# A change to a kernel

A Trainium2 kernel in Tile. Each change is traced through the code before it is run; then its result is given, and at the end why.

## The inputs

From the reference program:

~~~python
D_MODEL = 1024
BATCH = 1
SEQ = 1024
DEPTH = 2
N_HEADS = D_MODEL // 128
QK_NOPE_DIM = 64
QK_ROPE_DIM = 32
QK_HEAD_DIM = QK_NOPE_DIM + QK_ROPE_DIM
V_HEAD_DIM = 64
ATTN_WIDTH = N_HEADS * V_HEAD_DIM
Q_LORA_RANK = D_MODEL // 4
KV_LORA_RANK = D_MODEL // 4
ROPE_THETA = 10000.0
Q_BLOCK = 128
FOURIER_WIDTH = D_MODEL // 2
FOURIER_GROUP_DIM = 128
N_FOURIER_GROUPS = FOURIER_WIDTH // FOURIER_GROUP_DIM
N_BRANCHES = 2
NORM_EPS = 1e-6
IN_WIDTH = (Q_LORA_RANK + KV_LORA_RANK + QK_ROPE_DIM + ATTN_WIDTH
            + 2 * FOURIER_WIDTH + N_BRANCHES * D_MODEL)
DEPTH_2 = 1
D_MIX = D_MODEL
ATT_HEADS = 8
ATT_HEAD_DIM = 64
ATT_WIDTH = ATT_HEADS * ATT_HEAD_DIM
KV_LATENT = 128
IDX_HEADS = 8
IDX_DIM = 32
TOPK_MAX = 256
SSM_WIDTH = D_MIX - ATT_WIDTH
GROUP_CH = 16
N_GROUPS = SSM_WIDTH // GROUP_CH
STATE = 64
DT_MIN = 0.001
DT_MAX = 0.1
LN_EPS = 1e-5
RMS_EPS = 1e-6
DEEPNORM_ALPHA = (2 * DEPTH_2) ** 0.25
DEEPNORM_BETA = (8 * DEPTH_2) ** -0.25
def setup_inputs(seed=0):
    out = dict(first_inputs(seed))
    for name, value in second_inputs(seed + 1).items():
        if name != "x":
            out[name + "_2"] = value
    return out
def setup_inputs(seed=0):
    import zlib
    import numpy as np
    out = dict(_drawn_inputs(seed))
    spreads = {}
    factors = {'norm_g': 4.479,
     'q_latent_g': 8.0,
     'kv_latent_g': 8.0,
     'w_uq': 3.597,
     'w_ukv': 3.25,
     'q_head_g': 8.0,
     'k_head_g': 8.0,
     'w_attn_proj': 3.245,
     'b_merge': 8.0,
     'kv_norm_g_2': 8.0,
     'w_uk_2': 3.288,
     'w_uv_2': 2.678,
     'log_dt_2': 64.0,
     'a_re_2': 64.0,
     'a_im_2': 64.0,
     'b_re_2': 64.0,
     'b_im_2': 64.0,
     'c_re_2': 64.0,
     'c_im_2': 64.0,
     'b_glu_2': 64.0,
     'ln_b_2': 5.699}
    for name, (base, spread) in spreads.items():
        noise = np.random.default_rng([zlib.crc32(name.encode()), seed]).standard_normal(out[name].shape)
        drawn = base * np.exp(spread * noise) if base else spread * noise
        out[name] = __import__('jax').numpy.asarray(drawn.astype(out[name].dtype))
    for name, factor in factors.items():
        out[name] = (out[name] * factor).astype(out[name].dtype)
    return out
~~~

## The kernel

This version passes the check below. Parts that the changes do not touch are left out, as marked.

~~~python
import math
from contextlib import ExitStack
import numpy as np
import concourse.bass as bass
import concourse.tile as tile
from concourse import mybir
from concourse._compat import with_exitstack
from concourse.masks import make_identity
F32 = mybir.dt.float32
F32R = mybir.dt.float32r
I32 = mybir.dt.int32
AF = mybir.ActivationFunctionType
OP = mybir.AluOpType
AX = mybir.AxisListType
S = 1024
D = 1024
NT = 8
# ... lines 18 to 25 stand in the diff
    return b.astype(np.uint32).view(np.float32)
C_HI, C_LO, C_CF, C_SF, C_COS, C_SIN, C_ALT, C_END = 0, 2048, 4096, 4224, 4352, 4608, 4864, 5120
def shape_tables():
# ... lines 29 to 31 left out
    for fn, odd in ((np.cos, 0), (np.cos, 1), (np.sin, 0), (np.sin, 1)):
        ph = (t[:, None] * (2 * r[None, :] + odd)) % 1024
        kinds.append(fn(2 * np.pi * ph / 1024).astype(np.float32))
# ... lines 35 to 48 left out
    alt = np.broadcast_to(np.where(np.arange(256) % 2 == 0, 1.0, -1.0).astype(np.float32), (128, 256))
    return np.ascontiguousarray(np.concatenate([hi, lo, cf, sf, cos2, sin2, alt], 1), np.float32)
class Weights:
# ... lines 52 to 57 left out
    def add(self, *subs):
        self.chunks.append(subs)
    def load(self, upto):
        k = self.k
        while self.loaded < min(upto, len(self.chunks)):
            n = self.loaded
            self.raw[n] = []
            for shape, dmas in self.chunks[n]:
                t = k.raw([128] + list(shape), F32, "wraw")
                for dst, src in dmas:
                    k.nc.sync.dma_start(dst(t), src)
                self.raw[n].append(t)
            self.loaded += 1
    def split(self, upto):
        k = self.k
        while self.cut < min(upto, len(self.chunks)):
# ... lines 74 to 76 left out
            for t in self.raw.pop(n):
                hi = k.s(list(t.shape), F32R, "whi")
                lo = k.s(list(t.shape), F32R, "wlo")
                k.nc.vector.tensor_copy(hi, t)
                k.nc.vector.tensor_tensor(lo, t, hi.bitcast(F32), op=OP.subtract)
                self.parts[n].append((hi, lo))
# ... lines 83 to 91 left out
class Kernel:
    def __init__(self, ctx, tc, a, out):
# ... lines 94 to 96 left out
        self.cp = e(tc.tile_pool(name="consts", bufs=1))
        self.wp = e(tc.tile_pool(name="work", bufs=1))
        self.pp = e(tc.tile_pool(name="psum", bufs=1, space=bass.MemoryType.PSUM))
        self.dp = e(tc.tile_pool(name="spill", bufs=1, space=bass.MemoryType.DRAM))
        self.n = 0
        self.W = Weights(self)
    def nm(self, name):
        self.n += 1
# ... lines 105 to 110 stand in the diff
        return self.wp.tile(shape, dt, tag="sm", bufs=24, name=self.nm(name))
    def c(self, shape, dt=F32, name="c"):
        return self.cp.tile(shape, dt, name=self.nm(name))
    def A(self, shape, dt=F32):
        return self.pp.tile(shape, dt, tag="A", bufs=2, name=self.nm("pA"))
    def B(self, shape, dt=F32):
        return self.pp.tile(shape, dt, tag="B", bufs=4, name=self.nm("pB"))
    def dram(self, shape, name):
        return self.dp.tile(shape, F32, name=self.nm(name))
    def rstd(self, ss, n, inv, eps):
# ... lines 121 to 123 left out
        nc.gpsimd.tensor_scalar(q, ss, inv, eps, op0=OP.mult, op1=OP.add)
        y = self.sm(sh)
        nc.vector.tensor_scalar(y.bitcast(I32), q.bitcast(I32), -0.5, float(0x5F3759DF), op0=OP.mult, op1=OP.add)
        for _ in range(3):
# ... lines 128 to 136 left out
    def split_ps(self, hi, lo, ps):
        self.nc.scalar.activation(hi, ps, AF.Copy)
        self.nc.vector.tensor_tensor(lo, ps, hi.bitcast(F32), op=OP.subtract)
    def mm3(self, ps, terms, first=True, last=True):
        mm = []
        for sh, sl, mh, ml in terms:
            mm += [(sh, mh), (sh, ml), (sl, mh)]
        for i, (st, mv) in enumerate(mm):
            self.nc.tensor.matmul(ps, st, mv, start=first and i == 0, stop=last and i == len(mm) - 1)
    def setup(self):
# ... lines 147 to 153 left out
        nc.scalar.dma_start(self.cf, tb[:, C_CF:C_COS])
        self.rope = self.c([128, 2, 8, 32])
# ... lines 156 to 162 stand in the diff
        for name, ap, n in (("b_merge", a["b_merge"].rearrange("l b (f p) -> (l b f) p", p=128), 32),):
            nc.scalar.dma_start(rows[at:at + n, :], ap)
            self.col[name] = at
            at += n
        for name, n in (("b_glu_2", 8), ("d_skip_2", 4)):
            ap = a[name].rearrange("l (f p) -> (l f) p", p=128) if name == "b_glu_2" else \
                a[name].rearrange("l (f g) c -> (l f) (g c)", f=4)
            nc.scalar.dma_start(rows[at:at + n, :], ap)
            self.col[name] = at
            at += n
        for name in ("q_head_g", "k_head_g"):
            nc.scalar.dma_start(rows[at:at + 2, 0:64], a[name][:, 0:64])
# ... lines 175 to 177 left out
        ps = self.B([128, 64])
        nc.tensor.transpose(ps, rows, self.ident[:64, :64])
# ... lines 180 to 189 stand in the diff
        nc.vector.memset(self.cap, 3e38)
        nc.gpsimd.affine_select(self.cap, self.cap, pattern=[[-1, 128]], compare_op=OP.is_ge, fill=-3e38, base=0, channel_multiplier=1)
        self.cmask = self.c([128, 256])
        nc.vector.memset(self.cmask, 0.0)
        nc.gpsimd.affine_select(self.cmask[:, 128:256], self.cmask[:, 128:256], pattern=[[-1, 128]], compare_op=OP.is_ge,
# ... lines 195 to 201 stand in the diff
    def column(self, name, i, n=128):
        j = self.col[name] + i
        return self.cols[:n, j:j + 1]
    def wsub(self, src, k0, nk, c0, nc_):
        ap = src.rearrange("(k p) n -> p k n", p=128)[:, k0:k0 + nk, c0:c0 + nc_]
        return ([nk, nc_], [(lambda t: t, ap)])
    def wsub2(self, src, k0, nk, c0, c1):
        v = src.rearrange("(k p) n -> p k n", p=128)
        return ([nk, 2, 128], [(lambda t, j=j: t[:, :, j, :], v[:, k0:k0 + nk, c:c + 128])
                               for j, c in enumerate((c0, c1))])
    def layer_weights(self, l):
# ... lines 213 to 225 left out
        for _ in range(2):
            for c in range(4):
                W.add(self.wsub(a["w_out"][l], 0, 4, 256 * c, 256), self.wsub(a["w_out"][l], 4, 4, 256 * c, 256))
    def act_tiles(self, name):
        return [[[None, None] for _ in range(2)] for _ in range(4)]
# ... lines 231 to 233 left out
    def hT_at(self, T, kt, tok0, n):
        half, o = divmod(tok0, 512)
        hi, lo = T[kt // 2][half]
        return hi[:, kt % 2, o:o + n], lo[:, kt % 2, o:o + n]
# ... lines 238 to 251 stand in the diff
        half = pair // 2
        if pair % 2 == 0:
            self.new_half(T, half, name)
        o = 256 * (pair % 2)
        for p in range(4):
            ps = self.B([128, 2, 256])
            for k in range(2):
                for j in range(2):
                    kt = 2 * p + k
                    nc.tensor.transpose(ps[:, k, 128 * j:128 * j + 128], hs[j][:, 128 * kt:128 * kt + 128], self.ident)
            hi, lo = T[p][half]
            self.split_ps(hi[:, :, o:o + 256], lo[:, :, o:o + 256], ps)
    def fm(self, T, parts, c0, half):
        ps = self.B([128, 512])
        terms = []
        kt = 0
        for hi, lo in parts:
            for k in range(hi.shape[1]):
                mh, ml = self.hT_at(T, kt, 512 * half, 512)
                terms.append((hi[:, k, c0:c0 + 128], lo[:, k, c0:c0 + 128], mh, ml))
                kt += 1
        self.mm3(ps, terms)
        return ps
    def tm(self, ps, T, parts, tok0, c0=None, n=None):
        terms = []
        kt = 0
        for hi, lo in parts:
            for k in range(hi.shape[1]):
                sh, sl = self.hT_at(T, kt, tok0, 128)
                terms.append((sh, sl, hi[:, k, :], lo[:, k, :]))
                kt += 1
        self.mm3(ps, terms)
    def stage_p1(self, l, T):
        nc = self.nc
        wq = self.W.get()
        self.W.ahead()
# ... lines 288 to 295 stand in the diff
            cn = []
            for j in range(4):
# ... lines 298 to 304 stand in the diff
        def trans(pair, cn):
            half, o = pair // 2, 256 * (pair % 2)
# ... lines 307 to 316 left out
        for half in range(2):
            ss = self.sm([128, 4, 2])
# ... lines 319 to 335 stand in the diff
            for p in pend:
                trans(*p)
            pend = post(half, cs, ss)
        self.p1_tail = lambda: [trans(*p) for p in pend]
    def rope_tables(self, l):
        nc, a = self.nc, self.a
        out = {}
        for name, f in (("q_head_g", DK ** -0.5), ("k_head_g", 1.0)):
            g = self.sm([128, 64])
# ... lines 345 to 351 stand in the diff
                                               op0=OP.mult, op1=OP.mult)
            out[name[0]] = t
        return out
    def stage_fourier(self, l, T):
        nc = self.nc
        tabs = []
        for base in (C_HI, C_LO):
            row = []
            for j in range(2):
# ... lines 361 to 363 left out
                row.append(t)
            tabs.append(row)
# ... lines 366 to 369 left out
        def dft(g, yh, yl, sp, zs):
            p1 = self.B([128, 512])
            p2 = self.B([128, 512])
            for ps, kinds in ((p1, (0, 1)), (p2, (2, 3))):
                for i, kind in enumerate(kinds):
# ... lines 375 to 384 stand in the diff
            nc.vector.tensor_tensor(f[:, 1:512:2], p1[:, 256:512], p2s[:, 256:512], op=OP.subtract)
            nc.vector.tensor_tensor(f[:, 1022:512:-2], p1e[:, 1:256], p2s[:, 1:256], op=OP.add)
            nc.vector.tensor_tensor(f[:, 1023:512:-2], p1[:, 256:512], p2s[:, 256:512], op=OP.add)
            nc.vector.tensor_copy(f[:, 512:513], sp[:, 1:2])
            G = self.s([128, 1024], F32, "G")
            nc.vector.tensor_tensor(G, f, zs, op=OP.mult)
            d = self.dram([128, 1024], "Gd")
            nc.sync.dma_start(d, G)
            self.Gd.append(d)
        for g in range(4):
            parts = [(h.rearrange("p k a b -> p k (a b)"), lo.rearrange("p k a b -> p k (a b)")) for h, lo in self.W.get()]
            u = self.s([128, 1024], F32, "u")
            for half in range(2):
                ps = self.fm(T, parts, 0, half)
                nc.scalar.activation(u[:, 512 * half:512 * half + 512], ps, AF.Copy)
# ... lines 400 to 404 left out
            nc.vector.tensor_tensor(upm[:, 1, 1:512], u[:, 1:512], rev, op=OP.subtract)
            fo = self.s([128, 4, 256], F32, "fold")
            pv, mv = upm[:, 0], upm[:, 1]
            nc.vector.tensor_tensor(fo[:, 0, 0:1], u[:, 0:1], u[:, 512:513], op=OP.add)
            nc.vector.tensor_tensor(fo[:, 1, 0:1], u[:, 0:1], u[:, 512:513], op=OP.subtract)
            nc.vector.memset(fo[:, 2:4, 0:1], 0.0)
            nc.vector.tensor_tensor(fo[:, 0, 1:256], pv[:, 1:256], pv[:, 511:256:-1], op=OP.add)
# ... lines 412 to 424 stand in the diff
                nc.scalar.activation(z, ps, AF.Sigmoid)
                nc.vector.tensor_tensor(z, ps, z, op=OP.mult)
# ... lines 427 to 431 left out
            for tt in range(2):
                for kind in range(4):
                    nc.tensor.matmul(py[:, tt, kind, :], fo[:, kind, 128 * tt:128 * tt + 128],
# ... lines 435 to 439 left out
            nc.scalar.activation(sp, px[:, 0:3], AF.Copy)
# ... lines 441 to 443 left out
            pend.append((g, yh, yl, sp, zs))
        self.fourier_tail = lambda: dft(*pend.pop())
    def stage_gates(self, l, T, extra=None):
        nc = self.nc
        self.Za, self.Gate = [], []
        for i in range(10):
            parts = self.W.get()
            for j in range(2):
# ... lines 452 to 467 left out
                nc.sync.dma_start(d, o)
                (self.Za if i < 2 else self.Gate).append(d)
# ... lines 470 to 477 stand in the diff
        nc.vector.tensor_tensor(tmp[:, :, 16:32], self.kpe[:, :, 0:16], sk[:, :, 16:32], op=OP.mult)
        nc.vector.tensor_tensor(kr, kr, tmp, op=OP.add)
# ... lines 480 to 483 left out
        def gemm_kv(t):
# ... lines 485 to 487 left out
            for n in range(2):
                self.mm3(ps[:, 512 * n:512 * n + 512],
# ... lines 490 to 501 stand in the diff
        def fin_kv():
            s2 = self.sm([128, 8, 8])
            nc.gpsimd.tensor_tensor(s2, ssv, self.ssk[:, :, None].to_broadcast([128, 8, 8]), op=OP.add)
            rr = self.rstd(s2, [8, 8], 1.0 / DK, 1e-6)
            for t in range(NT):
# ... lines 507 to 509 left out
                nc.gpsimd.tensor_tensor(k[:, :, 64:96], kr[:, t:t + 1, :].to_broadcast([128, 8, 32]),
                                        r.to_broadcast([128, 8, 32]), op=OP.mult)
        def gemm_q(t):
            hi, lo = self.cqT[t // 4]
            o = 128 * (t % 4)
            ps = self.A([128, 2, 512])
            for n in range(2):
# ... lines 517 to 524 stand in the diff
            nc.vector.tensor_reduce(ssq[t // 4][:, t % 4], sq, axis=AX.X, op=OP.add)
        def fin_q(half):
            rr = self.rstd(ssq[half], [4, 8], 1.0 / DK, 1e-6)
            for t in range(4 * half, 4 * half + 4):
                q = self.q[t]
                r = rr[:, t % 4, :, None]
# ... lines 531 to 537 stand in the diff
                p.tensor_tensor(q[:, :, 64:96], q[:, :, 64:96], cq, op=OP.mult)
                p.tensor_tensor(q[:, :, 64:96], q[:, :, 64:96], tm, op=OP.add)
        ssv = self.sm([128, 8, 8])
        ssq = [self.sm([128, 4, 8]) for _ in range(2)]
        for t in range(NT):
# ... lines 543 to 548 left out
    def stage_attention(self, l):
# ... lines 550 to 553 left out
        def head_t(h, what, half):
            src, g = (self.q, gq) if what == "q" else (self.k, gk)
# ... lines 556 to 559 left out
            for j in range(4):
                nc.tensor.transpose(ps[:96, 128 * j:128 * j + 128], src[4 * half + j][:, h, :], self.ident)
            sl = slice(512 * half, 512 * half + 512)
            nc.scalar.activation(hi[:, sl], ps[:96, :], AF.Copy, scale=g)
            nc.vector.scalar_tensor_tensor(lo[:, sl], ps[:96, :], g, hi[:, sl].bitcast(F32), op0=OP.mult, op1=OP.subtract)
# ... lines 565 to 575 stand in the diff
            qh, ql = qk[h, "q"]
            kh, kl = qk[h, "k"]
            ps = self.A([128, 1024])
            c = slice(128 * qt, 128 * qt + 128)
# ... lines 580 to 582 left out
            nm = self.sm([128, 1])
            nc.vector.tensor_reduce(nm, ps, axis=AX.X, op=OP.max, negate=True)
            p = self.s([128, 1024], F32, "p")
            nc.scalar.activation(p, ps, AF.Exp, bias=nm, accum_out=self.rs[h // 2][:, qt, h % 2:h % 2 + 1])
            st[h, qt] = p
        pt = {}
        def trans(h, qt):
            p = st.pop((h, qt))
            if qt % 2 == 0:
                pt[h, qt // 2] = [(self.s([128, 4, 256], F32R, "pth"), self.s([128, 4, 256], F32R, "ptl")) for _ in range(2)]
            o = 128 * (qt % 2)
            for j in range(2):
                ps = self.B([128, 4, 128])
                for i in range(4):
                    kt = 4 * j + i
                    nc.tensor.transpose(ps[:, i, :], p[:, 128 * kt:128 * kt + 128], self.ident)
                hi, lo = pt[h, qt // 2][j]
                self.split_ps(hi[:, :, o:o + 128], lo[:, :, o:o + 128], ps)
        def pv(h, qp):
            ps = self.B([128, 256])
            tiles = pt.pop((h, qp))
            for kt in range(8):
                hi, lo = tiles[kt // 4]
                v = vh[h // 2][kt // 4][:, kt % 4, h % 2, :]
                mm = [(ps, v, hi), (ps[0:64, :], v[:, 0:64], lo)]
# ... lines 608 to 614 stand in the diff
        def pair_end(hp):
            rec = self.sm([128, 8, 2])
            nc.vector.reciprocal(rec, self.rs[hp])
# ... lines 618 to 620 left out
            nc.sync.dma_start(za, self.Za[hp])
            return lambda: pair_fin(hp, wide, za)
        def pair_fin(hp, wide, za):
            o = self.o[hp]
# ... lines 625 to 632 left out
            if hp == 3:
                self.Oz.append(o)
# ... lines 635 to 637 left out
            self.Oz.append(d)
# ... lines 639 to 643 left out
        steps = [(h, qt) for h in range(8) for qt in range(8)]
        ends = []
        for i in range(len(steps) + 4):
            if i < len(steps):
                h, qt = steps[i]
                if qt == 0 and h % 2 == 0:
                    self.rs[h // 2] = self.sm([128, 8, 2])
                    self.o[h // 2] = self.s([128, 1024], F32, "o")
                score(h, qt)
            if 1 <= i <= len(steps):
                trans(*steps[i - 1])
            if i < len(steps):
                h, qt = steps[i]
                if h < 7 and 2 <= qt <= 5:
                    what, half = [("k", 0), ("k", 1), ("q", 0), ("q", 1)][qt - 2]
                    head_t(h + 1, what, half)
                if h % 2 == 1 and qt == 6 and h < 7:
                    pair_v(h // 2 + 1)
                if h == 7 and qt % 2 == 1:
                    self.G.append(self.load_split(self.Gd[qt // 2], "G"))
            if i >= 3 and i % 2 == 1 and (i - 3) < len(steps):
                h, qt = steps[i - 3]
                pv(h, qt // 2)
                if h % 2 == 1 and qt // 2 == 3:
                    ends.append((i + 2, pair_end(h // 2)))
# ... lines 669 to 674 left out
    def split_sb(self, r, name):
        hi = self.s([128, 1024], F32R, name + "h")
        lo = self.s([128, 1024], F32R, name + "l")
        self.nc.scalar.activation(hi, r, AF.Copy)
        self.nc.vector.tensor_tensor(lo, r, hi.bitcast(F32), op=OP.subtract)
# ... lines 680 to 710 left out
    def stage_out(self, l, M, nxt):
# ... lines 712 to 714 left out
        for half in range(2):
            xs = []
# ... lines 717 to 743 left out
        self.ng = self.s([128, 1024], F32, "ng")
        self.bcast(self.ng, self.a["norm_g"][l], 1024)
    def first(self):
        T = self.act_tiles("h")
        self.x_src = [self.a["x"][0][128 * t:128 * t + 128, :] for t in range(NT)]
        xs = []
# ... lines 750 to 760 left out
    def layer(self, l, T, last):
# ... lines 762 to 771 left out
        def nxt(pair, xs):
            hs = list(xs) if last else self.norm_a(l + 1, xs)
# ... lines 774 to 784 left out
        for _ in range(2):
# ... lines 786 to 811 left out
    def s5_params(self):
# ... lines 813 to 820 left out
        ps = self.B([128, 3, 16])
# ... lines 822 to 856 left out
        self.rho = self.c([128, 16])
# ... lines 858 to 860 left out
        v.tensor_tensor(self.rho, m4, m4, op=OP.mult)
# ... lines 862 to 899 left out
        for i, name in enumerate(("c_re_2", "c_im_2")):
            cr = self.raw([128, 2, 2, 64], F32, "s5c")
            src = a[name][0].rearrange("(h a b) c p -> h b a c p", h=2, b=2)
# ... lines 903 to 914 left out
    def s5_quarter(self, Q, eng):
# ... lines 916 to 919 left out
        tmp = self.s([128, 2, 4, 8, 16], F32, "s5t")
# ... lines 921 to 934 left out
        tv = tmp.rearrange("p a g s c -> p a g (s c)")
# ... lines 936 to 943 left out
        def pe():
            vt = self.s([128, 2, 4, 128], F32, "Vt")
            for i in range(2):
# ... lines 947 to 949 left out
                nc.scalar.activation(vt[:, i], ps, AF.Copy)
# ... lines 951 to 960 left out
            nc.scalar.activation(K[:, :, 7:15, :], ps, AF.Copy)
# ... lines 962 to 974 left out
    def stage_index(self, T):
        nc = self.nc
        wp = self.W.get()
# ... lines 978 to 980 left out
        craw = self.s([128, 8, 128], F32, "craw")
        ss = self.sm([128, 8])
# ... lines 983 to 985 left out
        def post(t, qs, ks):
# ... lines 987 to 989 left out
            if t >= 2:
                q = self.s([96, 8, 128], F32R, "qiT")
                nc.scalar.activation(q, ps.bitcast(F32), AF.Copy)
                self.qiT.append(q)
            kst.append(ks)
# ... lines 995 to 997 left out
                    nc.tensor.transpose(pk[:, j, :], kst[t - 3 + j], self.identr)
                nc.vector.tensor_copy(self.kiT[:, 128 * (t - 3):128 * t + 128], pk.rearrange("p a b -> p (a b)").bitcast(F32))
# ... lines 1000 to 1007 stand in the diff
                nc.scalar.activation(qs[:, :, o:o + 32], pq, AF.Copy, scale=sc)
            nc.vector.scalar_tensor_tensor(qs[:, :, 64:96], pq, sc, qs[:, :, 0:32].bitcast(F32), op0=OP.mult, op1=OP.subtract)
            ks = self.s([128, 96], F32R, "ks")
            for o in (0, 64):
                nc.scalar.activation(ks[:, o:o + 32], ps[:, 384:416], AF.Copy)
            nc.vector.tensor_tensor(ks[:, 32:64], ps[:, 384:416], ks[:, 0:32].bitcast(F32), op=OP.subtract)
            nc.scalar.activation(self.wi[:, t, :], ps[:, 416:424], AF.Copy, scale=8.0 ** -0.5)
            pend.append((t, qs, ks))
# ... lines 1016 to 1020 left out
        r = self.rstd(ss, 8, 1.0 / 128, 1e-6)
        cn = self.s([128, 8, 128], F32, "cn")
        for t in range(NT):
            nc.vector.scalar_tensor_tensor(cn[:, t, :], craw[:, t, :], r[:, t:t + 1], self.kvg, op0=OP.mult, op1=OP.mult)
        self.ctok = (self.s([128, 8, 128], F32R, "ch"), self.s([128, 8, 128], F32R, "cl"))
        nc.scalar.activation(self.ctok[0], cn, AF.Copy)
        nc.vector.tensor_tensor(self.ctok[1], cn, self.ctok[0].bitcast(F32), op=OP.subtract)
# ... lines 1028 to 1035 left out
    def chunks(w):
        out, o = [], 0
        while o < w:
            n = min(512, w - o)
            out.append((o, max(n, 256)))
            o += 512
        return out
    def stage_scores(self):
# ... lines 1044 to 1046 left out
        for j in range(2, NT):
            w = 128 * (j + 1)
            acc = self.s([128, w], F32, "score")
            for h in range(8):
# ... lines 1051 to 1056 left out
                if h == 0:
                    nc.vector.tensor_scalar(acc, r, wv, None, op0=OP.mult)
                else:
                    nc.vector.scalar_tensor_tensor(acc, r, wv, acc, op0=OP.mult, op1=OP.add)
            nc.vector.tensor_tensor(acc[:, w - 128:w], acc[:, w - 128:w], cap, op=OP.min)
            self.sc[j] = acc
    def topk(self):
        nc = self.nc
        v = nc.vector
        js = list(range(2, NT))
# ... lines 1067 to 1070 left out
        for i, j in enumerate(js):
            w = 128 * (j + 1)
            v.tensor_scalar(scr[:, :w], sc[j], 0.0, None, op0=OP.is_ge, op1=OP.add, accum_out=cnt[:, i:i + 1])
# ... lines 1074 to 1087 left out
        for bit in range(30, -1, -1):
            tr, c, take = self.sm([128, n], I32), self.sm([128, n]), self.sm([128, n], I32)
            v.tensor_scalar(tr, val, 1 << bit, None, op0=OP.bitwise_or)
            for i, j in enumerate(js):
                w = 128 * (j + 1)
                v.tensor_scalar(scr[:, :w], sc[j], tr.bitcast(F32)[:, i:i + 1], None, op0=OP.is_ge, op1=OP.add,
                                accum_out=c[:, i:i + 1])
# ... lines 1095 to 1118 left out
    def stage_proj2(self, T, tick):
        nc = self.nc
        self.Ud, self.Qd, self.Ad, self.Sd = [], [], [], []
        for i in range(8):
            parts = self.W.get()
            for j in range(2):
# ... lines 1125 to 1127 left out
                for half in range(2):
                    ps = self.fm(T, parts, 128 * j, half)
                    if kind == 0:
                        ov = o.rearrange("p (s k) -> p k s", s=8)[:, 64 * half:64 * half + 64, :]
                        nc.scalar.activation(ov, ps.rearrange("p (k s) -> p k s", s=8), AF.Copy)
                    elif kind == 1:
                        nc.scalar.activation(o[:, 512 * half:512 * half + 512], ps, AF.Copy)
# ... lines 1135 to 1143 left out
                (self.Ud, self.Qd, self.Ad, self.Sd)[kind].append(d)
    def stage_s5(self, tick):
# ... lines 1146 to 1148 left out
        def front(Q):
# ... lines 1150 to 1154 left out
            W = st["W"] = self.s([128, 8, 8, 16], F32, "Wl")
# ... lines 1156 to 1163 left out
        def vgemm(st):
# ... lines 1165 to 1172 left out
            nc.scalar.activation(v, ps.rearrange("p i g k -> p i (g k)"), AF.Copy)
            st["vv"] = v
        def scan(st, Q):
            v = st["vv"]
# ... lines 1177 to 1183 stand in the diff
            pool.tensor_tensor(a, v, ec[0], op=OP.mult)
            pool.tensor_tensor(b, v, ec[1], op=OP.mult)
            w = self.s([128, 2, 512], F32, "w5")
            pool.tensor_tensor(w[:, 0], a[:, 0], b[:, 1], op=OP.add)
            pool.tensor_tensor(w[:, 1], a[:, 1], b[:, 0], op=OP.subtract)
# ... lines 1189 to 1196 left out
            pool.tensor_tensor(X[:, 0, :, 1:128], av[:, 0, :, 0:127], bv[:, 1, :, 0:127], op=OP.subtract)
# ... lines 1198 to 1201 left out
        def out(st, Q):
# ... lines 1203 to 1213 left out
            nc.scalar.activation(y.rearrange("p (a b) k -> p b a k", b=2), ps, AF.Copy)
# ... lines 1215 to 1218 left out
            self.Yd.append(d)
# ... lines 1220 to 1231 left out
        for f in range(4):
# ... lines 1233 to 1237 left out
            ys.append(s)
            tick(2)
        for s in ys:
            nc.scalar.activation(s, s, AF.Gelu_apprx_tanh)
            hi, lo = self.s([128, 1024], F32R, "Yh"), self.s([128, 1024], F32R, "Yl")
            nc.scalar.activation(hi, s, AF.Copy)
            nc.vector.tensor_tensor(lo, s, hi.bitcast(F32), op=OP.subtract)
            Y.append((hi, lo))
            tick(1)
        self.Md = [None] * 8
        for i in range(4):
# ... lines 1249 to 1253 left out
            for half in range(2):
# ... lines 1255 to 1257 left out
                for b in (1, 0):
                    ps = self.B([128, 4, 128])
                    self.mm3(ps.rearrange("p s k -> p (s k)"),
# ... lines 1261 to 1267 stand in the diff
                    tick(1.5)
                nc.vector.scalar_tensor_tensor(ov[:, :, nat], pss[1], self.column("b_glu_2", i), g, op0=OP.add, op1=OP.mult)
# ... lines 1270 to 1273 left out
    def stage_dsa(self):
# ... lines 1275 to 1281 left out
        ps = self.B([128, 4, 128])
        for i in range(4):
            nc.tensor.transpose(ps[:, i, :], uk[:, 2 * i:2 * i + 2, :].rearrange("p h d -> p (h d)"), self.ident)
        for b in range(2):
            sl = slice(64 * b, 64 * b + 64)
            hv, lv = (w.rearrange("p (i b) c -> p i b c", b=2)[sl, :, b, :] for w in wz)
            nc.scalar.activation(hv, ps[sl], AF.Copy)
            nc.vector.tensor_tensor(lv, ps[sl], hv.bitcast(F32), op=OP.subtract)
# ... lines 1290 to 1292 left out
        nc.scalar.activation(wv[:, :, 0:64], uv, AF.Copy)
        nc.vector.tensor_tensor(wv[:, :, 64:128], uv, wv[:, :, 0:64].bitcast(F32), op=OP.subtract)
# ... lines 1295 to 1309 left out
        def score(h, j):
# ... lines 1311 to 1316 left out
            mx, nm = self.sm([128, 1]), self.sm([128, 1])
            p = self.s([128, w], F32, "p")
            mask = self.sc[j] if j >= 2 else self.cmask[:, 128 - 128 * j:256]
            nc.vector.tensor_tensor_reduce(p, ps[:, :w], mask, op0=OP.add, op1=OP.max, scale=1.0, scalar=-3e38, accum_out=mx)
            nc.gpsimd.tensor_scalar(nm, mx, -0.125, 0.0, op0=OP.mult, op1=OP.add)
            nc.scalar.activation(p, p, AF.Exp, bias=nm, scale=0.125, accum_out=rs[h // 2][:, j, h % 2:h % 2 + 1])
            st[h, j] = p
        def trans(h, j):
            p = st.pop((h, j))
            if j % 2 == 0:
# ... lines 1327 to 1329 left out
                i, kt = divmod(j + 1, 4)
                for t in pt[h, j // 2][i]:
                    nc.gpsimd.memset(t[:, kt, 0:128].bitcast(F32), 0.0)
            o = 128 * (j % 2)
            for i in range((j + 4) // 4):
                n = min(4, j + 1 - 4 * i)
                ps = self.B([128, n, 128])
                for k in range(n):
                    kt = 4 * i + k
                    nc.tensor.transpose(ps[:, k, :], p[:, 128 * kt:128 * kt + 128], self.ident)
                hi, lo = pt[h, j // 2][i]
                self.split_ps(hi[:, 0:n, o:o + 128], lo[:, 0:n, o:o + 128], ps)
        def pv(h, jp):
# ... lines 1343 to 1345 left out
            self.mm3(ps, [(ch[:, kt, :], cl[:, kt, :], tiles[kt // 4][0][:, kt % 4, :], tiles[kt // 4][1][:, kt % 4, :])
                          for kt in range(nk)])
# ... lines 1348 to 1351 left out
        def values(h):
            hi, lo = ol.pop(h)
            b = 64 * (h % 2)
            for half in range(2):
                sl = slice(512 * half, 512 * half + 512)
# ... lines 1357 to 1363 stand in the diff
            rec = self.sm([128, 8, 2])
            nc.vector.reciprocal(rec, rs[hp])
# ... lines 1366 to 1368 left out
            nc.sync.dma_start(ga, self.Ad[hp])
            def fin():
                o = o_[hp]
# ... lines 1372 to 1381 left out
                self.Md[hp] = d
# ... lines 1383 to 1386 left out
        for i in range(len(steps) + 5):
# ... lines 1388 to 1397 left out
            if i >= 3 and i % 2 == 1 and i - 3 < len(steps):
                h3, j3 = steps[i - 3]
                pv(h3, j3 // 2)
                if j3 // 2 == 3:
                    later.append((i + 1, lambda h=h3: values(h)))
                    if h3 % 2 == 1:
                        def end(hp=h3 // 2, at=i + 3):
                            later.append((at, pair_end(hp)))
                        later.append((i + 1, end))
# ... lines 1407 to 1410 left out
    def stage_final(self):
# ... lines 1412 to 1415 left out
        self.bcast(lg, self.a["ln_g_2"][0], 1024)
        self.bcast(lb, self.a["ln_b_2"][0], 1024)
        for half in range(2):
            xs = []
            sums = [self.sm([128, 4]) for _ in range(4)]
            for j in range(4):
                x = self.s([128, 1024], F32, "x")
                nc.sync.dma_start(x, self.x_src[4 * half + j])
                xs.append(x)
            for c in range(4):
                parts = self.W.get()
                for j in range(4):
# ... lines 1428 to 1430 left out
                    for k in range(8):
                        wh, wl = parts[k // 4]
                        terms.append((M[k][0][:, 128 * t:128 * t + 128], M[k][1][:, 128 * t:128 * t + 128],
                                      wh[:, k % 4, :], wl[:, k % 4, :]))
                    self.mm3(ps, terms)
                    xc = xs[j][:, 256 * c:256 * c + 256]
                    nc.vector.scalar_tensor_tensor(xc, xc, alpha, ps, op0=OP.mult, op1=OP.add, accum_out=sums[j][:, c:c + 1])
                    if j == 0:
                        self.W.ahead()
                    if c == 3:
                        x = xs[j]
                        mu, var = self.sm([128, 1]), self.sm([128, 1])
# ... lines 1443 to 1449 stand in the diff
                        nc.sync.dma_start(self.out[0][128 * t:128 * t + 128, :], x)
    def block2(self, T):
# ... lines 1452 to 1465 left out
        for _ in gen:
# ... lines 1467 to 1469 left out
    def run(self):
        for l in range(LAYERS):
            self.layer_weights(l)
        self.block2_weights()
        T = self.first()
        for l in range(LAYERS):
            T = self.layer(l, T, l == LAYERS - 1)
# ... lines 1477 to 1482 left out
_INS = ["x", "norm_g", "w_in", "q_latent_g", "kv_latent_g", "w_uq", "w_ukv", "q_head_g", "k_head_g", "w_attn_proj",
        "w_fourier_proj", "b_merge", "w_out", "w_in_2", "kv_norm_g_2", "w_uk_2", "w_uv_2", "log_dt_2", "a_re_2", "a_im_2",
        "b_re_2", "b_im_2", "c_re_2", "c_im_2", "d_skip_2", "w_glu_2", "b_glu_2", "w_out_2", "ln_g_2", "ln_b_2"]
def kernel(**inputs):
# ... lines 1487 to 1493 left out
    for name in _INS + ["tables"]:
        a = shape_tables() if name == "tables" else _np.ascontiguousarray(inputs[name])
        arrays[f"in_{name}_dram"] = a
        args[name] = nc.dram_tensor(f"in_{name}_dram", a.shape, _mybir.dt.from_np(a.dtype), kind="ExternalInput").ap()
# ... lines 1498 to 1502 left out
~~~

## The check

Each version is built for the chip and then run in the instruction-level simulator with its race detector on. The run must end, and the outputs must be finite and agree with the reference within bounds. A version can fail by a data race, a semaphore race, a deadlock, NaN or inf, wrong values, a read of memory that it has not written, or a refusal by the build. The simulator fills memory that was never written with NaN and refuses most reads of bytes that still belong to an earlier tile. Tile gives a tile its slot at its first write; tiles of one tag take their slots in the order in which the code first writes them, while other ready work may be reordered; a deadlock over slots is found when the kernel is built.

## Change 1, to the kernel above

~~~diff
--- before.py
+++ after.py
@@ -18,8 +18,9 @@
 H = 8
 DK = 96
 LAYERS = 2
-NSLOT = 40
+NSLOT = 39
 NRAW = 6
+NMID = 7
 def _round12(a):
     b = np.ascontiguousarray(a, np.float32).view(np.uint32).astype(np.uint64)
     b = ((b + 0x7FF + ((b >> 12) & 1)) >> 12) << 12
@@ -105,6 +106,8 @@
         return f"{name}_{self.n}"
     def s(self, shape, dt=F32, name="s"):
         return self.wp.tile(shape, dt, tag="s", bufs=NSLOT, name=self.nm(name))
+    def m(self, shape, dt=F32, name="m"):
+        return self.wp.tile(shape, dt, tag="m", bufs=NMID, name=self.nm(name))
     def raw(self, shape, dt=F32, name="raw"):
         return self.wp.tile(shape, dt, tag="raw", bufs=NRAW, name=self.nm(name))
     def sm(self, shape, dt=F32, name="sm"):
@@ -156,7 +159,7 @@
         nc.scalar.dma_start(self.rope, tb[:, C_COS:C_ALT].rearrange("p (a t d) -> p a t d", a=2, t=8))
         self.alt = self.c([128, 256])
         nc.scalar.dma_start(self.alt, tb[:, C_ALT:C_END])
-        rows = self.c([64, 128])
+        rows = self.s([64, 128], F32, "rows")
         nc.vector.memset(rows, 1.0)
         self.col = {}
         at = 0
@@ -180,10 +183,6 @@
         nc.scalar.activation(self.cols, ps, AF.Copy)
         i = self.col["q_head_g"]
         nc.vector.tensor_scalar(self.cols[:64, i:i + 2], self.cols[:64, i:i + 2], DK ** -0.5, None, op0=OP.mult)
-        self.latg = self.c([128, LAYERS, 512])
-        for l in range(LAYERS):
-            for j, name in enumerate(("q_latent_g", "kv_latent_g")):
-                self.bcast(self.latg[:, l, 256 * j:256 * j + 256], a[name][l], 256)
         self.kvg = self.c([128, 128])
         self.bcast(self.kvg, a["kv_norm_g_2"][0], 128)
         self.cap = self.c([128, 128])
@@ -195,7 +194,6 @@
                                 fill=-1e30, base=0, channel_multiplier=1)
         self.rank = self.c([128, 6])
         nc.gpsimd.iota(self.rank, pattern=[[128, 6]], base=2, channel_multiplier=1, allow_small_or_imprecise_dtypes=True)
-        self.junk = self.c([128, 1024], mybir.dt.bfloat16)
         self.hT = None
     def bcast(self, dst, vec, n):
         self.nc.scalar.dma_start(dst, bass.AP(tensor=vec.tensor, offset=vec.offset, ap=[[0, 128], [1, n]]))
@@ -238,14 +236,12 @@
     def norm_a(self, l, xs):
         nc = self.nc
         ss = self.sm([128, 2])
+        hs = [self.s([128, 1024], F32, "h") for _ in xs]
         for j, x in enumerate(xs):
-            nc.scalar.activation(self.junk, x, AF.Square, accum_out=ss[:, j:j + 1])
+            nc.scalar.activation(hs[j], x, AF.Square, accum_out=ss[:, j:j + 1])
         r = self.rstd(ss, 2, 1.0 / D, 1e-6)
-        hs = []
         for j, x in enumerate(xs):
-            h = self.s([128, 1024], F32, "h")
-            nc.vector.scalar_tensor_tensor(h, x, r[:, j:j + 1], self.ng, op0=OP.mult, op1=OP.mult)
-            hs.append(h)
+            nc.vector.scalar_tensor_tensor(hs[j], x, r[:, j:j + 1], self.ng, op0=OP.mult, op1=OP.mult)
         return hs
     def to_features(self, T, pair, hs, name):
         nc = self.nc
@@ -288,8 +284,11 @@
         wkv = self.W.get()
         self.cqT = [None, None]
         self.ckvT = [None, None]
-        self.kpe = self.s([128, 8, 32], F32, "kpe")
-        ssk = self.ssk = self.s([128, 8], F32, "ssk")
+        self.kpe = self.m([128, 8, 32], F32, "kpe")
+        latg = self.m([128, 512], F32, "latg")
+        for j, name in enumerate(("q_latent_g", "kv_latent_g")):
+            self.bcast(latg[:, 256 * j:256 * j + 256], self.a[name][l], 256)
+        ssk = self.ssk = self.sm([128, 8])
         pend = []
         def post(half, cs, ss):
             r = self.rstd(ss, [4, 2], 1.0 / 256, 1e-6)
@@ -298,7 +297,7 @@
                 c = cs[j]
                 for b in range(2):
                     sl = slice(256 * b, 256 * b + 256)
-                    nc.vector.scalar_tensor_tensor(c[:, sl], c[:, sl], r[:, j, b:b + 1], self.latg[:, l, sl],
+                    nc.vector.scalar_tensor_tensor(c[:, sl], c[:, sl], r[:, j, b:b + 1], latg[:, sl],
                                                    op0=OP.mult, op1=OP.mult)
                 cn.append(c)
             return [(2 * half, cn[0:2]), (2 * half + 1, cn[2:4])]
@@ -319,17 +318,17 @@
             cs = []
             for j in range(4):
                 t = 4 * half + j
-                c = self.s([128, 512], F32, "c")
+                c = self.m([128, 512], F32, "c")
                 p1 = self.B([128, 256])
                 self.tm(p1, T, wq, 128 * t)
+                nc.scalar.activation(c[:, 0:256], p1, AF.Square, accum_out=ss[:, j, 0:1])
                 nc.scalar.activation(c[:, 0:256], p1, AF.Copy)
-                nc.scalar.activation(self.junk[:, :256], p1, AF.Square, accum_out=ss[:, j, 0:1])
                 p2 = self.B([128, 288])
                 self.tm(p2, T, wkv, 128 * t)
+                nc.scalar.activation(c[:, 256:512], p2[:, 0:256], AF.Square, accum_out=ss[:, j, 1:2])
                 nc.scalar.activation(c[:, 256:512], p2[:, 0:256], AF.Copy)
+                nc.scalar.activation(self.kpe[:, t, :], p2[:, 256:288], AF.Square, accum_out=ssk[:, t:t + 1])
                 nc.scalar.activation(self.kpe[:, t, :], p2[:, 256:288], AF.Copy)
-                nc.scalar.activation(self.junk[:, :256], p2[:, 0:256], AF.Square, accum_out=ss[:, j, 1:2])
-                nc.scalar.activation(self.junk[:, :32], p2[:, 256:288], AF.Square, accum_out=ssk[:, t:t + 1])
                 cs.append(c)
             if half == 0:
                 self.W.ahead()
@@ -345,7 +344,7 @@
             v = a[name][l]
             for o, lo, n in ((0, 64, 32), (32, 80, 16), (48, 64, 16)):
                 self.nc.scalar.dma_start(g[:, o:o + n], bass.AP(tensor=v.tensor, offset=v.offset + lo, ap=[[0, 128], [1, n]]))
-            t = self.s([128, 2, 8, 32], F32, "rope")
+            t = self.m([128, 2, 8, 32], F32, "rope")
             for j in range(2):
                 nc.vector.scalar_tensor_tensor(t[:, j], self.rope[:, j], f,
                                                g[:, None, 32 * j:32 * j + 32].to_broadcast([128, 8, 32]),
@@ -375,10 +374,10 @@
                     self.mm3(ps[:, 256 * i:256 * i + 256],
                              [(yh[:, tt, kind, :], yl[:, tt, kind, :], tab(0, kind, tt), tab(1, kind, tt))
                               for tt in range(2)])
-            p2s = self.s([128, 512], F32, "p2s")
+            p2s = self.m([128, 512], F32, "p2s")
             nc.scalar.activation(p2s[:, 0:256], p2[:, 0:256], AF.Copy)
             nc.vector.scalar_tensor_tensor(p2s[:, 256:512], self.alt, sp[:, 2:3], p2[:, 256:512], op0=OP.mult, op1=OP.add)
-            p1e = self.s([128, 256], F32, "p1e")
+            p1e = self.m([128, 256], F32, "p1e")
             nc.vector.scalar_tensor_tensor(p1e, self.alt, sp[:, 0:1], p1[:, 0:256], op0=OP.mult, op1=OP.add)
             f = self.s([128, 1024], F32, "f")
             nc.vector.tensor_tensor(f[:, 0:512:2], p1e, p2s[:, 0:256], op=OP.subtract)
@@ -412,13 +411,13 @@
             nc.vector.tensor_tensor(fo[:, 1, 1:256], pv[:, 1:256], pv[:, 511:256:-1], op=OP.subtract)
             nc.vector.tensor_tensor(fo[:, 2, 1:256], mv[:, 1:256], mv[:, 511:256:-1], op=OP.subtract)
             nc.vector.tensor_tensor(fo[:, 3, 1:256], mv[:, 1:256], mv[:, 511:256:-1], op=OP.add)
+            zs = self.s([128, 1024], F32, "zs")
             v = self.sm([128, 3])
             acc = self.sm([128, 1])
-            nc.vector.scalar_tensor_tensor(self.junk[:, :256], fo[:, 0, :], 1.0, self.alt, op0=OP.mult, op1=OP.mult, accum_out=acc)
+            nc.vector.scalar_tensor_tensor(zs[:, 0:256], fo[:, 0, :], 1.0, self.alt, op0=OP.mult, op1=OP.mult, accum_out=acc)
             nc.vector.tensor_copy(v[:, 0:1], pv[:, 256:257])
             nc.vector.tensor_tensor(v[:, 1:2], acc, pv[:, 256:257], op=OP.add)
             nc.vector.tensor_copy(v[:, 2:3], mv[:, 256:257])
-            zs = self.s([128, 1024], F32, "zs")
             for half in range(2):
                 ps = self.fm(T, parts, 128, half)
                 z = zs[:, 512 * half:512 * half + 512]
@@ -470,8 +469,8 @@
     def stage_qkv(self, l):
         nc = self.nc
         tabs = self.rope_tables(l)
-        kr = self.s([128, 8, 32], F32, "kr")
-        tmp = self.s([128, 8, 32], F32, "krt")
+        kr = self.m([128, 8, 32], F32, "kr")
+        tmp = self.m([128, 8, 32], F32, "krt")
         ck, sk = tabs["k"][:, 0], tabs["k"][:, 1]
         nc.vector.tensor_tensor(kr, self.kpe, ck, op=OP.mult)
         nc.vector.tensor_tensor(tmp[:, :, 0:16], self.kpe[:, :, 16:32], sk[:, :, 0:16], op=OP.mult)
@@ -490,12 +489,14 @@
                          [(hi[:, k, o:o + 128], lo[:, k, o:o + 128], wkv[k][0][:, 0, 512 * n:512 * n + 512],
                            wkv[k][1][:, 0, 512 * n:512 * n + 512]) for k in range(2)])
             pv = ps.rearrange("p (h d) -> p h d", h=8)
-            k = self.s([128, 8, 96], F32, "k")
+            kt, qt = self.s([128, 1024], F32, "k"), self.s([128, 1024], F32, "q")
+            k, q = (x[:, 0:768].rearrange("p (h d) -> p h d", h=8) for x in (kt, qt))
             self.k.append(k)
+            self.q.append(q)
+            self.v.append([x[:, 768:1024].rearrange("p (h d) -> p h d", h=4) for x in (kt, qt)])
             nc.scalar.activation(k[:, :, 0:64], pv[:, :, 0:64], AF.Copy)
-            if t % 2 == 0:
-                self.v.append(self.s([128, 2, 8, 64], F32, "v"))
-            nc.scalar.activation(self.v[t // 2][:, t % 2], pv[:, :, 64:128], AF.Copy)
+            for i in range(2):
+                nc.scalar.activation(self.v[t][i], pv[:, 4 * i:4 * i + 4, 64:128], AF.Copy)
             sq = self.s([128, 8, 64], F32, "sq")
             nc.scalar.activation(sq, k[:, :, 0:64], AF.Square)
             nc.vector.tensor_reduce(ssv[:, t], sq, axis=AX.X, op=OP.add)
@@ -517,8 +518,7 @@
                 self.mm3(ps[:, n, 0:384],
                          [(hi[:, k, o:o + 128], lo[:, k, o:o + 128], wq[k][0][:, 0, 384 * n:384 * n + 384],
                            wq[k][1][:, 0, 384 * n:384 * n + 384]) for k in range(2)])
-            q = self.s([128, 8, 96], F32, "q")
-            self.q.append(q)
+            q = self.q[t]
             nc.scalar.activation(q.rearrange("p (a h) d -> p a (h d)", a=2), ps[:, :, 0:384], AF.Copy)
             sq = self.s([128, 8, 96], F32, "sq")
             nc.scalar.activation(sq, q, AF.Square)
@@ -531,7 +531,7 @@
                 nc.vector.tensor_tensor(q, q, r.to_broadcast([128, 8, 96]), op=OP.mult)
                 cq = tabs["q"][:, 0, t:t + 1, :].to_broadcast([128, 8, 32])
                 sq_ = tabs["q"][:, 1, t:t + 1, :]
-                tm = self.s([128, 8, 32], F32, "qrt")
+                tm = self.m([128, 8, 32], F32, "qrt")
                 p = nc.gpsimd
                 p.tensor_tensor(tm[:, :, 0:16], q[:, :, 80:96], sq_[:, :, 0:16].to_broadcast([128, 8, 16]), op=OP.mult)
                 p.tensor_tensor(tm[:, :, 16:32], q[:, :, 64:80], sq_[:, :, 16:32].to_broadcast([128, 8, 16]), op=OP.mult)
@@ -565,11 +565,11 @@
         vh = {}
         def pair_v(hp):
             ts = [self.s([128, 4, 2, 128], F32R, "vh") for _ in range(2)]
-            for i in range(4):
-                src = self.v[i][:, :, 2 * hp:2 * hp + 2, :]
-                dst = ts[i // 2][:, 2 * (i % 2):2 * (i % 2) + 2]
-                nc.scalar.activation(dst[:, :, :, 0:64], src, AF.Copy)
-                nc.gpsimd.tensor_tensor(dst[:, :, :, 64:128], src, dst[:, :, :, 0:64].bitcast(F32), op=OP.subtract)
+            for t in range(NT):
+                src = self.v[t][hp // 2][:, 2 * (hp % 2):2 * (hp % 2) + 2, :]
+                dst = ts[t // 4][:, t % 4]
+                nc.scalar.activation(dst[:, :, 0:64], src, AF.Copy)
+                nc.gpsimd.tensor_tensor(dst[:, :, 64:128], src, dst[:, :, 0:64].bitcast(F32), op=OP.subtract)
             vh[hp] = ts
         st = {}
         def score(h, qt):
@@ -608,7 +608,7 @@
                 for j, (o, w, m) in enumerate(mm if kt < 7 else mm[::-1]):
                     nc.tensor.matmul(o, w, m[:, kt % 4, :], start=kt == 0 and j == 0, stop=kt == 7 and j == 1,
                                      skip_group_check=True)
-            tmp = self.s([64, 256], F32, "ot")
+            tmp = self.m([64, 256], F32, "ot")
             nc.scalar.activation(tmp, ps[64:128, :], AF.Copy)
             b = 64 * (h % 2)
             nc.vector.tensor_tensor(self.o[h // 2][b:b + 64, 256 * qp:256 * qp + 256], ps[0:64, :], tmp, op=OP.add)
@@ -1000,8 +1000,8 @@
         for t in range(NT):
             ps = self.B([128, 424])
             self.tm(ps, T, wp, 128 * t)
+            nc.scalar.activation(craw[:, t, :], ps[:, 0:128], AF.Square, accum_out=ss[:, t:t + 1])
             nc.scalar.activation(craw[:, t, :], ps[:, 0:128], AF.Copy)
-            nc.scalar.activation(self.junk[:, :128], ps[:, 0:128], AF.Square, accum_out=ss[:, t:t + 1])
             qs = self.s([128, 8, 96], F32R, "qs")
             pq = ps[:, 128:384].rearrange("p (h d) -> p h d", h=8)
             for o in (0, 32):
@@ -1177,7 +1177,7 @@
             e = st["e"].rearrange("p (i n) -> p i n", i=2)
             ec = [e[:, i:i + 1, :].to_broadcast([128, 2, 512]) for i in range(2)]
             a, b = self.s([128, 2, 512], F32, "ra"), self.s([128, 2, 512], F32, "rb")
-            rho = self.s([128, 4, 128], F32, "rho")
+            rho = self.m([128, 4, 128], F32, "rho")
             pool.tensor_copy(rho, self.rho[:, 4 * Q:4 * Q + 4, None].to_broadcast([128, 4, 128]))
             pool.memset(rho[:, :, 0:1], 0.0)
             rf = rho.rearrange("p g k -> p (g k)")
@@ -1261,7 +1261,7 @@
                              [(wh[:, k, b, :], wl[:, k, b, :], Y[k][0][:, sl], Y[k][1][:, sl]) for k in range(4)])
                     pss.append(ps.rearrange("p s k -> p k s"))
                     if b == 1:
-                        g = self.s([128, 128, 4], F32, "sg")
+                        g = self.m([128, 128, 4], F32, "sg")
                         nc.scalar.activation(g, pss[0], AF.Sigmoid, bias=self.column("b_glu_2", 4 + i))
                     if half == 0 and b == 1:
                         self.W.ahead()
@@ -1357,7 +1357,7 @@
                 ps = self.B([128, 512])
                 nc.tensor.matmul(ps, wv[:, h, :], hi[:, sl], start=True, stop=False, skip_group_check=True)
                 nc.tensor.matmul(ps[0:64, :], wv[:, h, 0:64], lo[:, sl], start=False, stop=True, skip_group_check=True)
-                tmp = self.s([64, 512], F32, "ot")
+                tmp = self.m([64, 512], F32, "ot")
                 nc.scalar.activation(tmp, ps[64:128, :], AF.Copy)
                 nc.vector.tensor_tensor(o_[h // 2][b:b + 64, sl], ps[0:64, :], tmp, op=OP.add)
         def pair_end(hp):
@@ -1443,7 +1443,7 @@
                         nc.vector.tensor_reduce(mu, sums[j], axis=AX.X, op=OP.add)
                         nc.vector.tensor_scalar(mu, mu, 1.0 / D, None, op0=OP.mult)
                         nc.vector.tensor_scalar(x, x, mu, None, op0=OP.subtract)
-                        nc.scalar.activation(self.junk, x, AF.Square, accum_out=var)
+                        nc.scalar.activation(self.s([128, 1024], F32, "sqj"), x, AF.Square, accum_out=var)
                         r = self.rstd(var, 1, 1.0 / D, 1e-5)
                         nc.vector.scalar_tensor_tensor(x, x, r, lg, op0=OP.mult, op1=OP.mult)
                         nc.vector.tensor_tensor(x, x, lb, op=OP.add)
~~~

### Trace

1. The hunks, in order.
 - NSLOT goes from 40 to 39, and NMID = 7.
 - A new helper `m` uses tag "m" with 7 buffers.
 - `rows` moves from consts to tag "s".
 - The constants `latg` and `junk` are removed.
 - `norm_a` squares into the `h` tiles.
 - `stage_p1`: `kpe`, a per-layer `latg` and the `c` tiles move to "m", `ssk` moves to "sm", and each Square now precedes its Copy.
 - `rope`, `p2s`, `p1e`, `kr`, `krt`, `qrt`, both `ot`, `rho` and `sg` move to "m".
 - `zs` is taken earlier and holds the product scratch.
 - V moves into the tails of the `k` and `q` tiles, and `pair_v` is re-indexed.
 - `craw` takes the Square first.
 - `stage_final` gets an "s" tile `sqj`.

2. Space. An "s" slot is 4096 bytes and an "m" slot 2048 (512 fp32: `c`, `rope`, `rho`, `sg`). Added: 7 × 2048 = 14336. Removed: 4096 (one slot), 4096 (`latg`), 2048 (`junk`, bf16) and 512 (`rows`), which is 10752. Growth is 3584 bytes per partition. Some constants are in lines left out, so the total cannot be formed, and no finding rests on it.

3. `rows` on "s": `nc.vector.memset(rows, 1.0)` covers the whole [64,128] before the DMAs and the transpose, so every byte read has been written.

4. `norm_a`: both `h` tiles are first written by Square on ScalarE, then overwritten by `nc.vector.scalar_tensor_tensor(hs[j], x, ...)`. The write-after-write on one tile is tracked by Tile. The number of `h` tiles is unchanged.

5. `stage_p1`, order of Square and Copy. Is the square left in `c`? The line `nc.scalar.activation(c[:, 0:256], p1, AF.Copy)` now comes second and covers the same 256 columns. The same holds for 256:512 and for `kpe[:, t, :]`. The values are right.

6. `stage_p1`, slots of "m". The trips, with 7 slots:
 - Before the loop: `latg` is written by DMA (1).
 - Half 0, t = 0: `c0` and `kpe` (3). Then t = 1, 2, 3: `c1`, `c2`, `c3` (6).
 - `pend` is empty, so `for p in pend: trans(*p)` does nothing. `pend = post(half, cs, ss)` normalises in place and returns the same tiles through `cn.append(c)`.
 - Half 1, t = 4: `c4` (7). All slots are taken.
 - t = 5: `c5` needs an eighth.

7. Which of the seven can be freed before `c5` is written?
 - `kpe` is read in `stage_qkv` by `nc.vector.tensor_tensor(kr, self.kpe, ck, op=OP.mult)`, and it is still being written by t = 5, 6 and 7.
 - `latg` is read by `post(1, ...)`, after all of half 1.
 - `c4` is read by `post(1, ...)` as well.
 - `c0` to `c3` are in `pend` and are handed to `trans(pair, cn)`. That call stands after the whole `for j in range(4)` loop of half 1: the hunk covers that loop down to `self.W.ahead()`, and `for p in pend:` follows it at the indentation of the half loop.
 
 So the first slot to come back depends on `trans`, which the code places after `c7`. Ten tiles are live at that point against seven slots. On the old "s" tag, 40 slots hid this.

8. Can reordering bring `trans` forward? It is other work, and its inputs `c0` and `c1` are ready once `post(0)` has run. The body of `trans` is left out, but its arguments are token-major tiles, its products are `cqT` and `ckvT`, and transposes need a PSUM tile. The kernel's PSUM helpers shown are A and B, and every printed transpose onto a helper's tile (among them `rows`, `to_features`, attention `trans`, DSA `trans`) uses `self.B`. Taking B, with 4 buffers, first writes go in code order:
 - t = 4: `p1` and `p2` are read into `c4` and `kpe`, and are freed.
 - t = 5: `p1` takes a buffer. Its reader is `activation(c[:, 0:256], p1, AF.Square, ...)`, the first write of `c5`, which has no slot. It stays.
 - t = 5 `p2` stays as well, since its readers write `c5`.
 - t = 6: `p1` and `p2` take the remaining two buffers and wait for `c6`, which follows `c5` in the tag.
 - t = 7: `p1` needs a buffer and none can be freed.
 - The transpose tile comes after t = 7 `p2` in tag B, so it cannot be written.
 
 The cycle is: `c5` waits for the release of `c0`, which waits for `trans`, which waits for a B buffer behind t = 7, which waits for t = 5 `p1` to be read, which waits for `c5`. If the unseen body used A, the cycle as written above would not be shown. That is the only open point visible.

9. `ssk` on "sm": it is a long-lived holder of one slot out of 24, and [128,8] fits the 256-byte slot. Other small tiles rotate through the rest, so no shortage follows from this alone.

10. Fourier: `zs[:, 0:256]` takes the product, then `nc.scalar.activation(z, ps, AF.Sigmoid)` overwrites both halves before `z` is read. `p2s` and `p1e` take two "m" slots, both consumed inside `dft`.

11. QKV: `k` uses columns 0:768 and V uses 768:1024 of the same tile. `v[t][i]` is written from heads 4i to 4i+3. `pair_v` with hp = 3 reads `v[t][1][:, 2:4]`, heads 6 and 7, which is right. For hp = 0 it is heads 0 and 1. `q` is now first written by its V part in `gemm_kv`, and `gemm_q` fills 0:768 later. Slots: 16 in place of 8 + 8 + 4.

12. The remaining "m" users (`kr`, `krt`, two `rope`, `qrt`, `ot`, `rho`, `sg`) total at most a handful at once. `craw` is copied after its Square. `sqj` is an extra "s" tile with no reader, so it is released at once.

13. Weighing. The arithmetic hunks keep their values. The certain shortage is in the first layer's `stage_p1`: ten live "m" tiles against seven slots, with the release placed after the allocations. With B as the PSUM tag of `trans` this closes a cycle on every schedule, and it should be found while the kernel is built. The forecast is a deadlock over slots, with the left-out body of `trans` as the main uncertainty.

Verdict before the run: it deadlocks (chance of passing: 10 in 100).

### Result

The version deadlocked.

~~~text
DeadlockException: Deadlock detected!
Tile c_164_756 (needed by I-782, InstActivation from kernel.py::324) is waiting for a slot of tag 'm' of pool 'work' (bufs=7); all of that tag's slots are held by c_133_429, c_136_486, c_139_543, c_142_600, c_161_699, kpe_129_423, latg_130_424.
Tile pB_171_871 (needed by I-872, InstMatmult from kernel.py::148) is waiting for a slot of tag 'B' of pool 'psum' (bufs=4); all of that tag's slots are held by pB_165_757, pB_166_784, pB_168_814, pB_169_841.
If the tiles on a line above must be live at the same time, raise bufs= for their tag or give some of them another tag.
  line 1499, in kernel: with _tile.TileContext(nc) as tc:
~~~

## Trying a fix

Steps 6 to 8 found it: c_164_756 is `c5`, and the seven holders are `c0` to `c4`, kpe_129_423 and latg_130_424. pB_171_871 waits behind it. The pending `trans` calls must stand before the second half's `c` tiles, which also keeps `c` on tag "m".

~~~diff
--- before.py
+++ after.py
@@ -316,4 +316,6 @@
         for half in range(2):
             ss = self.sm([128, 4, 2])
+            for p in pend:
+                trans(*p)
             cs = []
             for j in range(4):
@@ -333,6 +335,4 @@
             if half == 0:
                 self.W.ahead()
-            for p in pend:
-                trans(*p)
             pend = post(half, cs, ss)
         self.p1_tail = lambda: [trans(*p) for p in pend]
~~~

The transposes of `c0` to `c3` now precede `c4` to `c7` in code and take their PSUM buffers first. Live "m" tiles are then `kpe`, `latg` and four `c`, six of seven, while the older `c` tiles drain. In the Fourier stage four `c`, `kpe`, `p2s` and `p1e` would make seven if all were live at once. No bytes are added, but later slot counts stay untested, and they are the main risk. Chance of passing: 76 in 100.

The patched version passed the check.

The run confirms that moving `trans` cures the fault for the check, with every "m" tile of the change and `NMID = 7` kept and the SBUF total fitting; the patched version was not run on a chip. The forecast's PSUM order and its Fourier count of seven rest on left-out lines: the body of `trans` and the call of `p1_tail`. The plan's "must" was too strong: `c4` had the seventh slot, so it is `c5` that needs a release, and the message also offers a larger `bufs=` or another tag.

## Why change 1 failed

The deciding rule is stated for Tile: a slot comes at the first write, in code order within a tag, so a release that depends on work placed after further first writes may come too late. Before the change the `c` tiles shared the 40 slots of tag "s", and half 0 could wait in `pend` through all of half 1. With `trans` ahead of the `j` loop, half 0's four tiles can drain before the second `c` of half 1 needs a slot, and the peak need no longer exceeds seven.

On a chip. The build stops while the instructions are being ordered, so no program exists and nothing reaches a chip.

The trace in hindsight. The forecast was right, and steps 6 to 8 decided it. Step 8 rested on the left-out body of `trans` ("If the unseen body used A"); the result settles that nothing released a `c` in time, though it does not print which PSUM tag `trans` uses. Step 2 left the space total open (growth 3584 bytes); the patched version keeps those tags and fits.

To carry over. When tiles move from a large pool tag to a small one, count those live at once across the software-pipelined halves, including tiles held in a pending list, and check whether their release stands after further first writes of the same tag or needs PSUM buffers held by the stalled work.
